# A change to a kernel

A Trainium2 kernel in raw Bass. Each change is traced through the code before it is run; then its result is given, and at the end why.

## The inputs

From the reference program:

~~~python
D_MODEL = 1024
BATCH = 1
SEQ = 512
DEPTH = 1
DEC_BATCH = 8
DEC_SEQ = 8
PAST_LEN = 4096
PAGE_SIZE = 128
N_HEADS = 8
HEAD_DIM = 64
D_ATTN = N_HEADS * HEAD_DIM
D_CONV = 512
CONV_W = 31
N_IDX_HEADS = 8
IDX_DIM = 32
TOPK_MAX = 256
D_FF = 2816
ROPE_THETA = 10000.0
EPS = 1e-6
Q_BLOCK = 128
IDX_W_SCALE = (N_IDX_HEADS * IDX_DIM) ** -0.5
SPLIT_SIZES = [D_CONV, D_CONV, D_ATTN, D_ATTN, D_ATTN, N_IDX_HEADS * IDX_DIM, IDX_DIM, N_IDX_HEADS, D_MODEL, D_MODEL]
P_IN = sum(SPLIT_SIZES)
SPLIT_AT = [int(i) for i in np.cumsum(SPLIT_SIZES)[:-1]]
kernel_name = "macaron_conv_dsa_hybrid_step"
_drawn_inputs = setup_inputs
def setup_inputs(seed: int = 0) -> dict:
    key = jax.random.key(seed)
    ks = jax.random.split(key, 32)
    n_pages = PAST_LEN // PAGE_SIZE
    n_phys = (DEC_BATCH * n_pages * 5) // 4
    def nrm(k, shape, scale):
        return jax.random.normal(k, shape, jnp.float32) * scale
    def gain(k, shape):
        return 1.0 + 0.05 * jax.random.normal(k, shape, jnp.float32)
    perm = jax.random.permutation(ks[6], n_phys)[:DEC_BATCH * n_pages]
    return {
        "x_prompt": nrm(ks[0], (BATCH, SEQ, D_MODEL), 1.0),
        "x_sample": nrm(ks[1], (DEC_BATCH, DEC_SEQ, D_MODEL), 1.0),
        "cache_k": nrm(ks[2], (DEPTH, n_phys, PAGE_SIZE, N_HEADS, HEAD_DIM), 1.0),
        "cache_v": nrm(ks[3], (DEPTH, n_phys, PAGE_SIZE, N_HEADS, HEAD_DIM), 1.0),
        "cache_idx_k": nrm(ks[4], (DEPTH, n_phys, PAGE_SIZE, IDX_DIM), 1.0),
        "state_conv": nrm(ks[5], (DEPTH, DEC_BATCH, CONV_W - 1, D_CONV), 0.5),
        "page_table": perm.reshape(DEC_BATCH, n_pages).astype(jnp.int32),
        "g_ffn1": gain(ks[7], (DEPTH, D_MODEL)),
        "w_ffn1_in": nrm(ks[8], (DEPTH, D_MODEL, 2 * D_FF), D_MODEL ** -0.5),
        "w_ffn1_out": nrm(ks[9], (DEPTH, D_FF, D_MODEL), D_FF ** -0.5),
        "g_mix": gain(ks[10], (DEPTH, D_MODEL)),
        "w_in": nrm(ks[11], (DEPTH, D_MODEL, P_IN), D_MODEL ** -0.5),
        "g_q": gain(ks[12], (DEPTH, HEAD_DIM)),
        "g_k": gain(ks[13], (DEPTH, HEAD_DIM)),
        "w_dw": nrm(ks[14], (DEPTH, CONV_W, D_CONV), CONV_W ** -0.5),
        "b_dw": nrm(ks[15], (DEPTH, D_CONV), 0.02),
        "g_cln": gain(ks[16], (DEPTH, D_CONV)),
        "b_cln": nrm(ks[17], (DEPTH, D_CONV), 0.02),
        "w_cout": nrm(ks[18], (DEPTH, D_CONV, D_MODEL), D_CONV ** -0.5),
        "w_aout": nrm(ks[19], (DEPTH, D_ATTN, D_MODEL), D_ATTN ** -0.5),
        "w_o": nrm(ks[20], (DEPTH, D_MODEL, D_MODEL), D_MODEL ** -0.5),
        "g_ffn2": gain(ks[21], (DEPTH, D_MODEL)),
        "w_ffn2_in": nrm(ks[22], (DEPTH, D_MODEL, 2 * D_FF), D_MODEL ** -0.5),
        "w_ffn2_out": nrm(ks[23], (DEPTH, D_FF, D_MODEL), D_FF ** -0.5),
    }
def setup_inputs(seed=0):
    import zlib
    import numpy as np
    out = dict(_drawn_inputs(seed))
    spreads = {}
    factors = {'g_q': 8.0, 'b_dw': 4.428, 'g_cln': 3.105, 'b_cln': 8.0, 'g_ffn2': 2.868}
    for name, (base, spread) in spreads.items():
        noise = np.random.default_rng([zlib.crc32(name.encode()), seed]).standard_normal(out[name].shape)
        drawn = base * np.exp(spread * noise) if base else spread * noise
        out[name] = __import__('jax').numpy.asarray(drawn.astype(out[name].dtype))
    for name, factor in factors.items():
        out[name] = (out[name] * factor).astype(out[name].dtype)
    return out
~~~

## The kernel

This version passes the check below. Parts that the changes do not touch are left out, as marked.

~~~python
from contextlib import ExitStack
import numpy as np
import concourse.bass as bass
from concourse import mybir
ALU = mybir.AluOpType
ACT = mybir.ActivationFunctionType
AX = mybir.AxisListType
F32 = mybir.dt.float32
F32R = mybir.dt.float32r
BF16 = mybir.dt.bfloat16
I32 = mybir.dt.int32
P = 128
D = 1024
SEQ, NSEQ, NEW = 512, 8, 8
NS = NSEQ * NEW
NT = NS + SEQ
HALF = NT // 2
KD = D // P
FF = 2816
KF = FF // P
H, HD = 8, 64
DA = H * HD
KA = DA // P
IH, ID = 8, 32
CW = 31
DC = 512
KC = DC // P
# ... lines 28 to 32 left out
EPS = 1e-6
# ... lines 34 to 48 left out
def constants():
# ... lines 50 to 56 left out
    for name, d in (("rope", HD), ("ropei", ID)):
        half = d // 2
# ... lines 59 to 61 left out
    half, seq, qry = p % 32 // 16, 2 * (p // 32) + p % 16 // 8, p % 8
# ... lines 63 to 85 left out
def hybrid_step(nc, inp, con, out):
    ctx = ExitStack()
    with ctx:
        base0 = 16512
        used = {}
        def place(off, items):
            res = []
            for name, shape, dt in items:
                size = int(np.prod(shape[1:])) * (2 if dt == BF16 else 4)
                size = (size + 31) // 32 * 32
                assert off + size <= 229344, (name, off, size)
                res.append(nc.alloc_sbuf_tensor_at(name, list(shape), dt, offset=off))
                used[name] = (off, size)
                off += size
            return res, off
        (xT, h_hi, h_lo, w_raw, w_hi, w_lo, rstd, ident, ones, g1c, gmc, g2c, causal, ptile), arena = place(base0, [
            ("xT", (P, KD, NT), F32), ("h_hi", (P, KD, NT), F32R), ("h_lo", (P, KD, NT), F32R),
            ("w_raw", (P, 2, 1024), F32), ("w_hi", (P, 2, 1024), F32R), ("w_lo", (P, 2, 1024), F32R),
            ("rstd", (P, NT), F32), ("ident", (P, P), F32), ("ones", (P, P), F32),
            ("g1c", (P, KD), F32), ("gmc", (P, KD), F32), ("g2c", (P, KD), F32), ("causal", (P, P), F32),
            ("ptile", (P, 2), I32)])
# ... lines 107 to 111 left out
        (a_hi, a_lo, silu_g, prod_t), _ = place(arena, [
            ("a_hi", (P, KF, NT), F32R), ("a_lo", (P, KF, NT), F32R), ("silu_g", (P, 2, NT), F32), ("prod_t", (P, 2, NT), F32)])
        (sq, hf, xnat), _ = place(arena, [("sq", (P, KD, NT), F32), ("hf", (P, 3, NT), F32), ("xnat", (P, TB, D), F32)])
        (vns, vnp, qTp, kTp, qTs, kTs, iT, wisc, S, attT, idxT), m1 = place(arena, [
            ("vns", (NS, DA), F32), ("vnp", (P, 4, DA), F32), ("qTp", (P, KA, SEQ), F32), ("kTp", (P, KA, SEQ), F32),
            ("qTs", (P, KA, NS), F32), ("kTs", (P, KA, NS), F32), ("iT", (P, 3, NT), F32),
            ("wisc", (P, TB, IH), F32), ("S", (P, WIDTH), F32), ("attT", (P, KA, NT), F32), ("idxT", (P, 2, NS), I32)])
        (ring,), _ = place(used["vnp"][0], [("ring", (P, RING, 1024), F32)])
        (a1h, silu1, prod1), e_ = place(used["vnp"][0], [("a1h", (P, 8, SEQ), F32R), ("silu1", (P, 2, SEQ), F32), ("prod1", (P, 2, SEQ), F32)])
        assert e_ <= used["qTs"][0]
        (a1l,), _ = place(m1, [("a1l", (P, 8, SEQ), F32R)])
        (xs, hTs, tmps), e_ = place(used["S"][0], [("xs", (NS, D), F32), ("hTs", (P, KD, NS), F32), ("tmps", (NS, 512), F32)])
        assert e_ <= used["attT"][0]
        (xnp,), _ = place(used["h_hi"][0], [("xnp", (P, 4, D), F32)])
        (sqp,), _ = place(used["h_lo"][0], [("sqp", (P, KD, SEQ), F32)])
        (hfp,), _ = place(used["w_hi"][0], [("hfp", (P, 3, SEQ), F32)])
        (sq1,), e_ = place(used["vnp"][0], [("sq1", (P, KD, SEQ), F32)])
        assert e_ <= used["qTs"][0]
        (idxs, iros, qks, rt1s, rt2s), _ = place(m1, [
            ("idxs", (NS, 1, NI), F32), ("iros", (NS, 1, 12, ID), F32), ("qks", (NS, 2, DA), F32),
            ("rt1s", (NS, 2, H, 32), F32), ("rt2s", (NS, 2, H, 32), F32)])
        (U_p, yacc), _ = place(m1, [("U_p", (P, KC, CW - 1 + SEQ), F32), ("yacc", (P, KC, NT), F32)])
        (rp,), e_ = place(used["yacc"][0], [("rp", (P, 4, SEQ), F32)])
        (idxn,), _ = place(used["yacc"][0], [("idxn", (P, 4, NI), F32)])
# ... lines 136 to 142 stand in the diff
        (ikn,), _ = place(m1, [("ikn", (P, PAGE * ID), F32)])
        (qn,), _ = place(used["kTp"][0], [("qn", (P, 4, DA), F32)])
        (rt1, rt2), _ = place(used["qTp"][0], [("rt1", (P, 4, H, 32), F32), ("rt2", (P, 4, H, 32), F32)])
        (qrep,), _ = place(used["S"][0], [("qrep", (NS, IH, 4, ID), F32)])
        (ikT, qbd, wst, relud), _ = place(m2, [
            ("ikT", (P, 2, 32, P), F32), ("qbd", (P, NSEQ, 2, P), F32), ("wst", (P, NSEQ, 2, 2, 32), F32), ("relud", (P, 4, 512), F32)])
        (a_s, aTs), _ = place(used["qbd"][0], [("a_s", (NS, FF), F32), ("aTs", (P, KF, NS), F32)])
        (hns,), _ = place(used["a_s"][0], [("hns", (NS, D), F32)])
        (EQ, CUM, SEL), _ = place(m2, [("EQ", (P, WIDTH), F32), ("CUM", (P, WIDTH), F32), ("SEL", (P, WIDTH), F32)])
        (permm, unperm, newmask, slotno, iTp, cnts, spread), lookups = place(used["attT"][0], [
            ("permm", (NS, P), F32), ("unperm", (P, NS), F32), ("newmask", (P, NS), F32), ("slotno", (NS, TOPK_S), F32),
            ("iTp", (P, 2, P), F32), ("cnts", (P, 8), F32), ("spread", (P, 2, 2, 2, 32), F32)])
        (RTi,), _ = place(used["S"][0], [("RTi", (P, 16, P), I32)])
        (adig, bdig, ohA, ohB), _ = place(m2, [
            ("adig", (P, 16, P), BF16), ("bdig", (P, 16, P), BF16), ("ohA", (P, 2, NPAGE, 16, 8), BF16), ("ohB", (P, 2, NPAGE, 16, 8), BF16)])
        (tmpi,), _ = place(used["ohA"][0], [("tmpi", (P, 16, P), I32)])
        (X, lblo, pgp), _ = place(used["ohB"][0] + used["ohB"][1], [("X", (P, NSEQ, P), F32), ("lblo", (P, 8, P), F32), ("pgp", (P, 64, 16), F32)])
        (bd,), _ = place(m2, [("bd", (P, P, 16), F32)])
        (dptb,), _ = place(used["ohA"][0] + used["tmpi"][1], [("dptb", (P, P, 16), F32)])
        (ptb, ptf, dpt, cend, prl, pgs), e_ = place(lookups, [
            ("ptb", (P, NSEQ * NPAGE), I32), ("ptf", (P, NSEQ * NPAGE), F32), ("dpt", (P, NSEQ * NPAGE), F32),
            ("cend", (P, 16), F32), ("prl", (P, 2, P), F32), ("pgs", (P, 2, NS), F32)])
        assert e_ <= used["attT"][0] + used["attT"][1]
        (kv, G, qb, kprod, sgb, U_s, nlog), _ = place(m2, [
            ("kv", (P, KV, 2, DA), F32), ("G", (P, 16, NS), F32), ("qb", (P, 4, DA), F32), ("kprod", (P, 2, DA), F32),
            ("sgb", (P, 2, NT), F32), ("U_s", (P, KC, NSEQ, CW - 1 + NEW), F32), ("nlog", (NS, H, NS), F32)])
        (L, zq), e_ = place(used["qb"][0], [("L", (NS, H, TOPK_S + NS), F32), ("zq", (P, 4, 2, 56), F32)])
        assert e_ <= used["sgb"][0]
        (pT, pnT, mz), e_ = place(used["L"][0], [("pT", (P, 2, H, NS), F32), ("pnT", (NS, H, NS), F32), ("mz", (P, 2, DA), F32)])
        assert e_ <= used["zq"][0]
        (conv_mean, ysq), _ = place(used["sgb"][0], [("conv_mean", (P, NT), F32), ("ysq", (P, KC, NT), F32)])
        (stn, unat), e_ = place(used["attT"][0], [("stn", (120, 2, DC), F32), ("unat", (P, 2, DC), F32)])
        assert e_ <= used["attT"][0] + used["attT"][1]
        (bias_new, m8, headmask, qsel), e_ = place(used["S"][0], [
            ("bias_new", (P, 3, SEQ), F32), ("m8", (P, 8), F32), ("headmask", (P, DA), F32), ("qsel", (P, 16), F32)])
        assert e_ <= used["attT"][0]
        (ropetp, ropeip, iro), e_ = place(used["attT"][0], [
            ("ropetp", (P, TB, HD), F32), ("ropeip", (P, TB, ID), F32), ("iro", (P, 4, 12, ID), F32)])
        assert e_ <= used["attT"][0] + used["attT"][1]
        (pTp, gpack), e_ = place(used["iT"][0], [("pTp", (P, 2, 4, P), F32), ("gpack", (P, KC, NS), F32)])
        assert e_ <= used["wisc"][0]
        (Lp, Pp, mzb), e_ = place(used["h_lo"][0], [("Lp", (P, 2, SEQ), F32), ("Pp", (P, 4, SEQ), F32), ("mzb", (P, 2, DA), F32)])
# ... lines 185 to 191 stand in the diff
        wi_dram = nc.dram_tensor("wi_scratch", (NS, IH), F32, kind="Internal").ap()
        gate_dram = nc.dram_tensor("gate_scratch", (8, P, 2 * NT), F32, kind="Internal").ap()
        sems = {}
        def S_(name):
            if name not in sems:
                sems[name] = ctx.enter_context(nc.semaphore(name))
            return sems[name]
# ... lines 199 to 204 left out
        UM = UA
        UO = UM + 8
        U2 = UO + 8
        C_FFN = 11 + 6
        ROOT = {"sample 1": 1, "prompt 1": 2, "sample 2": 3, "qk sample": 4, "prompt 2": 5, "q": 6, "k": 7, "conv": 8, "all 3": 9}
# ... lines 210 to 235 left out
        def pair_ps(half, m):
            return ps[:, 4 * half + 2 * m:4 * half + 2 * m + 2, 0:HALF]
        def halves(ap):
            return ap.rearrange("p (h n) -> p h n", h=2)
        win_v = inp["w_in"].rearrange("o (k p) n -> p (o k) n", p=P)
        @block.sync
        def _(sp):
            n_ring = [0]
            def stream(src):
                i = n_ring[0]
                n = src.shape[1] * src.shape[2]
                if i >= RING:
                    sp.wait_ge(S_("ring_used"), i - RING + 1)
                sp.dma_start(ring[:, i % RING, 0:n].rearrange("p (k n) -> p k n", k=src.shape[1]), src).then_inc(S_(f"ring{i % RING}"), 16)
                n_ring[0] += 1
            def load(u, src, slot, n):
                sp.wait_ge(S_("lo_ready"), u + 1)
                sp.sem_inc(S_("turns"), 1)
                dst = w_raw[:, slot, 0:n]
                sp.dma_start(dst.rearrange("p (k n) -> p k n", k=src.shape[1]), src).then_inc(S_(f"raw{slot}"), 16)
# ... lines 256 to 283 left out
            def query_load(n):
                if n >= 4:
                    sp.wait_ge(S_("kv_used"), n - 3)
                sp.dma_start(qb[:, n % 4, :], q_dram[n:n + 1, :].to_broadcast([P, DA])).then_inc(S_(f"qb{n % 4}"), 16)
            sent = [0]
            def queries(u):
                while sent[0] < NS and (u >= in_unit(9) + 4 if sent[0] < 4 else KEYS[sent[0] - 4] + 3 <= u):
                    if sent[0] == 0:
                        sp.wait_ge(S_("nat_stored"), 1)
                        sp.wait_ge(S_("idxT_ready"), 1)
# ... lines 294 to 307 left out
            def native_load(m, src, n):
                if m >= 6:
                    sp.wait_ge(S_("ring_used"), N_RING + m - 5)
                elif m in (1, 4):
                    sp.wait_ge(S_("lo_ready"), UA + (2 if m == 1 else 1))
                else:
                    sp.wait_ge(S_("unit_used"), UA + (1 if m in (0, 5) else 2))
                sp.dma_start(wn[:, SLOT[m % 6], 0:n].rearrange("p (k n) -> p k n", k=src.shape[1]), src).then_inc(S_(f"ring{(N_RING + m) % RING}"), 16)
# ... lines 316 to 319 left out
            for m in range(NB, NATIVE):
# ... lines 321 to 326 left out
                if n == 10:
                    sp.wait_ge(S_("qk_ready"), 3)
                    for b in range(4):
                        for key, src in (("k_", kn[:, b, :]), ("v_", vnp[:, b, :]), ("ik_", iro[:, b, 8, :])):
                            sp.dma_start(out[key + "prompt"][P * b:P * (b + 1)], src).then_inc(S_("kv_out"), 16)
                if n == 13:
                    sp.wait_ge(S_("kv_out"), 16 * 12)
                    for b in range(2):
                        sp.dma_start(stn[:, b, :], inp["state_conv"][0, 4 * b:4 * b + 4].rearrange("s t c -> (s t) c")).then_inc(S_("state_in"), 16)
# ... lines 336 to 349 stand in the diff
                    load(UO + 2 * i + j, vo[:, 4 * j:4 * j + 4, bass.ds(i * 256, 256)], j, 1024)
            ffn(U2, inp["w_ffn2_in"], inp["w_ffn2_out"])
            for tb in range(TB):
                sp.wait_ge(S_("y_ready"), 2 * (tb + 1))
                dst = out["y_sample"] if tb == 0 else out["y_prompt"][P * (tb - 1):P * tb]
                sp.dma_start(dst, xnat[0:NS if tb == 0 else P, tb, :]).then_inc(S_("y_out"), 16)
            sp.wait_ge(S_("y_out"), 16 * TB)
        @block.tensor
        def _(pe):
# ... lines 359 to 363 left out
            def unit(u, slot, x_hi, x_lo, kc0, nk, half, first, last, between=None):
                pe.wait_ge(S_("lo_ready"), u + 3)
                hi = w_hi[:, slot, 0:nk * 256].rearrange("p (k n) -> p k n", k=nk)
                lo = w_lo[:, slot, 0:nk * 256].rearrange("p (k n) -> p k n", k=nk)
                for m in range(2):
                    if m and between:
                        between()
                    for k in range(nk):
                        for w, x, fst in ((hi, x_hi, True), (hi, x_lo, False), (lo, x_hi, False)):
                            for hf_ in range(2):
                                mm = pe.matmul(ps[:, 4 * half + 2 * m + hf_, 0:HALF], w[:, k, m * P:(m + 1) * P],
                                               x[:, kc0 + k, hf_ * HALF:(hf_ + 1) * HALF],
                                               start=(first and k == 0 and fst), stop=(last and k == nk - 1 and w is lo))
                mm.then_inc(S_("unit_used"), 1)
            def norm_sums(n):
# ... lines 379 to 383 left out
                mm.then_inc(S_("sums_ready"), 1)
            def prompt_sums(n, bank, squares):
# ... lines 386 to 388 left out
                mm.then_inc(S_("sums_ready"), 1)
# ... lines 390 to 399 left out
            def prompt_unit(u, x_hi, x_lo, c0, kc0, nk, half, first, last):
# ... lines 401 to 408 left out
                mm.then_inc(S_("unit_used"), 1)
# ... lines 410 to 668 left out
            def mix_unit(n):
# ... lines 670 to 678 left out
                half = 1 if n in (2, 3, 6, 7) else 0
# ... lines 680 to 688 left out
            def values(b):
                g, r, a0 = b // 8, b % 8 // 2, 2 * (b % 2)
                if b % 8 < 2 and g >= 2:
                    pe.wait_ge(S_("mz_ready"), g - 1)
# ... lines 693 to 700 left out
                        if c == 1:
                            mm.then_inc(S_("pv_used"), 1)
            def group_out(g):
# ... lines 704 to 710 stand in the diff
                pe.wait_ge(S_("logits_ready"), NS + 1)
                pe.wait_ge(S_("u_ready"), 4)
                for h in range(H):
# ... lines 714 to 716 left out
            def probs_turn():
                pe.wait_ge(S_("shift_ready"), 2)
                for c in range(2):
                    for h in range(H):
                        pe.transpose(ps[:, 5 + c, h * NS:(h + 1) * NS], L[:, h, c * P:(c + 1) * P], ident[0:NS, 0:NS])
                for h in range(H):
# ... lines 723 to 732 stand in the diff
                for f in range(8):
                    if f >= 2:
                        pe.wait_ge(S_("qkT_evac"), f + 1)
                    for j in range(KA):
# ... lines 737 to 761 left out
            pe.wait_ge(S_("us_state"), 1 + 2 * KC)
            pe.wait_ge(S_("unat_evac"), 2)
            steps = [(b, h) for b in range(4) for h in range(H)]
            def plogits(i):
                b, h = steps[i]
                r = 64 * (h % 2)
                if i >= 2:
                    pe.wait_ge(S_("plog_used"), i - 1)
                pe.matmul(ps[:, i % 2, 0:P * (b + 1)], qTp[r:r + 64, h // 2, P * b:P * (b + 1)], kTp[r:r + 64, h // 2, 0:P * (b + 1)],
                          start=True, stop=True).then_inc(S_("plog_done"), 1)
            def pturn(i):
# ... lines 773 to 778 left out
                mm.then_inc(S_("pturn_done"), 1)
            def pvalue(i):
# ... lines 781 to 783 left out
                if i >= 4:
                    pe.wait_ge(S_("patt_evac"), i // 2 - 1)
                for kb in range(b + 1):
# ... lines 787 to 792 stand in the diff
                if 2 <= i <= len(steps) + 1:
                    pturn(i - 2)
                if i >= 3:
# ... lines 796 to 825 stand in the diff
            pe.wait_ge(S_("pong_free"), C_FFN + 13)
            for tb in range(TB):
                n = NS if tb == 0 else P
                c0 = 0 if tb == 0 else NS + P * (tb - 1)
# ... lines 830 to 837 left out
        def _(act):
            own = [0]
            def link(ins):
                own[0] += 1
                ins.then_inc(S_("act_own"), 1)
            def settle():
                act.wait_ge(S_("act_own"), own[0])
            def split_hi(u, slot, n=1024, k=None):
                act.wait_ge(S_(f"raw{slot}"), 16 * (k + 1))
                act.wait_ge(S_("unit_used"), u + 1)
                act.activation(w_hi[:, slot, 0:n], w_raw[:, slot, 0:n], ACT.Copy).then_inc(S_("hi_ready"), 1)
# ... lines 849 to 851 left out
            def root(n):
                act.wait_ge(S_("ms_ready"), ROOT["all 3"])
                act.activation(rstd[:, :], rstd[:, :], ACT.Sqrt).then_inc(S_("root_ready"), 1)
                for k in range(KD):
                    act.wait_ge(S_("hf_ready"), KD * n + k + 1)
                    act.activation(h_hi[:, k, :], hf[:, k % 3, :], ACT.Copy).then_inc(S_("hhi_ready"), 1)
            def ffn(u0, ping0, f):
                with act.Fori(0, FF // 256) as i:
                    h0 = u0 // 2
                    split_hi(4 * i + (u0 + 1), 1, k=2 * i + h0)
                    split_hi(4 * i + (u0 + 2), 0, k=2 * i + (h0 + 1))
                    act.wait_ge(S_("unit_used"), 4 * i + (u0 + 4))
                    act.wait_ge(S_("prod_taken"), 2 * i + (22 * f + 1))
                    for m in range(2):
                        ins = act.activation(halves(silu_g[:, m, :]), pair_ps(0, m), ACT.Silu)
                        ins.then_inc(S_("silu_ready" if m == 0 else "ping_free"), 1)
                    split_hi(4 * i + (u0 + 3), 1, k=2 * i + (h0 + 1))
                    split_hi(4 * i + (u0 + 4), 0, k=2 * i + (h0 + 2))
                for i in range(2):
                    h0 = u0 // 2 + 22
# ... lines 872 to 880 left out
            def sample_norm(n):
                act.activation(hns[:, :], xs[:, :], ACT.Square, accum_out=small[0:NS, 48:49]).then_inc(S_("ssq_ready"), 1)
                act.wait_ge(S_("ms_ready"), ROOT[f"sample {n + 1}"])
# ... lines 884 to 888 left out
            def evac_a(t):
                c = 4 if t < 5 else 2
                act.wait_ge(S_("aT_done"), t + 1)
                act.activation(aTs[:, 4 * t:4 * t + c, :], ps[:, 4 + t % 2, 0:c * NS].rearrange("p (c n) -> p c n", c=c), ACT.Copy).then_inc(S_("aT_evac"), 1)
# ... lines 893 to 897 left out
            def prompt_norm(n, h_f):
                act.wait_ge(S_("ms_ready"), ROOT[f"prompt {n + 1}"])
# ... lines 900 to 1024 left out
            for i in range(8):
# ... lines 1026 to 1037 left out
                if i == 2:
                    act.wait_ge(S_("logitsT_done"), 2)
                    act.activation(pT[:, :, :, :], ps[:, 5:7, :].rearrange("p c (h q) -> p c h q", h=H), ACT.Copy).then_inc(S_("probsT_evac"), 1)
                    act.activation(pnT[:, :, :], ps[0:NS, 7, :].rearrange("p (h q) -> p h q", h=H), ACT.Copy).then_inc(S_("probsT_evac"), 1)
# ... lines 1042 to 1058 left out
            for b in range(2):
                act.wait_ge(S_("st_done"), b + 1)
                for j in range(KC):
                    act.activation(U_s[:, j, 4 * b:4 * b + 4, 0:CW - 1], ps[:, b, j * 120:(j + 1) * 120].rearrange("p (s t) -> p s t", s=4),
                                   ACT.Copy).then_inc(S_("us_state"), 1)
            act.wait_ge(S_("unat_done"), 1)
            act.activation(unat[:, 0, :], ps[:, 2, :], ACT.Copy).then_inc(S_("unat_evac"), 1)
            act.activation(unat[0:NS, 1, :], ps[0:NS, 3, :], ACT.Copy).then_inc(S_("unat_evac"), 1)
# ... lines 1067 to 1069 left out
            def pexp(i):
                b = i // H
                nk = P * (b + 1)
                act.wait_ge(S_("plog_used"), i + 1)
                if i >= 4:
                    act.wait_ge(S_("pturn_done"), i - 3)
                act.activation(Pp[:, i % 4, 0:nk], Lp[:, i % 2, 0:nk], ACT.Exp, scale=-1.0, bias=small[:, 52 + i % 4:53 + i % 4],
                               accum_out=small[:, 56 + i % 4:57 + i % 4]).then_inc(S_("pexp_ready"), 1)
            def pscale(i):
                nk = P * (i // H + 1)
                act.wait_ge(S_("psum_ready"), i + 1)
                act.activation(Pp[:, i % 4, 0:nk], Pp[:, i % 4, 0:nk], ACT.Copy, scale=small[:, 60 + i % 4:61 + i % 4]).then_inc(S_("pprob_ready"), 1)
            def pevac(i):
                b = i // H
                act.wait_ge(S_("pturn_done"), i + 1)
# ... lines 1085 to 1088 left out
            def pout(i):
                b, hp = i // 8, (i % 8) // 2
                act.wait_ge(S_("patt_done"), i + 1)
                act.activation(attT[:, hp, NS + P * b:NS + P * (b + 1)], ps[:, 6 + i // 2 % 2, 0:P], ACT.Copy).then_inc(S_("patt_evac"), 1)
# ... lines 1093 to 1100 left out
                if i >= 3 and (i - 3) % 2 == 1:
                    pout(i - 3)
                if i % 3 != 2 and 12 + 2 * (i // 3) + i % 3 < 32:
                    fill(12 + 2 * (i // 3) + i % 3)
# ... lines 1105 to 1119 stand in the diff
            root(2)
            ffn(U2, C_FFN, 1)
        @block.vector
        def _(dve):
            own = [0]
            def link(ins):
                own[0] += 1
                ins.then_inc(S_("dve_own"), 1)
                return ins
            def settle():
                dve.wait_ge(S_("dve_own"), own[0])
            def lk(ins):
                link(ins)
                settle()
# ... lines 1134 to 1137 left out
            def norm(n, gain):
                dve.wait_ge(S_("sums_ready"), 5)
                dve.tensor_scalar(halves(rstd[:, :]), ps[:, 0:2, 0:HALF], 1.0 / D, EPS, ALU.mult, ALU.add).then_inc(S_("ms_ready"), 1)
                dve.wait_ge(S_("root_ready"), ROOT["all 3"])
                lk(dve.reciprocal(rstd[:, :], rstd[:, :]))
                def low(k):
                    dve.wait_ge(S_("hhi_ready"), KD + 1 + k + 1)
                    dve.tensor_tensor(h_lo[:, k, :], hf[:, k % 3, :], h_hi[:, k, :].bitcast(F32), ALU.subtract).then_inc(S_("h_ready"), 1)
# ... lines 1146 to 1154 left out
            def ffn(u0, f):
                with dve.Fori(0, FF // 256) as i:
                    for j in range(1, 5):
                        split_lo(4 * i + (u0 + j), j % 2)
                    dve.wait_ge(S_("unit_used"), 4 * i + (u0 + 6))
                    dve.wait_ge(S_("ping_free"), i + (C_FFN + 1))
                    for m in range(2):
                        dve.tensor_tensor(halves(prod_t[:, m, :]), halves(silu_g[:, m, :]), pair_ps(1, m), ALU.mult).then_inc(S_("prod_taken"), 1)
                    dve.wait_ge(S_("prod_taken"), 2 * i + (22 * f + 3))
                    dve.sem_inc(S_("pong_free"), 1)
                    for m in range(2):
                        dve.tensor_copy(a_hi[:, bass.ds(2 * i + m, 1), :].rearrange("p o n -> p (o n)"), prod_t[:, m, :]).then_inc(S_("ahi_ready"), 1)
# ... lines 1167 to 1172 left out
                for i in range(2):
                    for half in range(2):
# ... lines 1175 to 1177 left out
                        dve.wait_ge(S_("unit_used"), 12 * i + (u0 + 44 + 6 * half + 5 + 3))
                        for m in range(2):
                            xm = halves(xT[:, 4 * i + 2 * half + m, :])
                            ins = dve.scalar_tensor_tensor(out=xm, in0=pair_ps(half, m), scalar=0.5, in1=xm, op0=ALU.mult, op1=ALU.add)
                            ins.then_inc(S_("x_updated" if m == 0 else ("ping_free" if half == 0 else "pong_free")), 1)
            dve.sem_inc(S_("lo_ready"), 2)
            dve.sem_inc(S_("unit_used"), 2)
            dve.sem_inc(S_("merge_free"), 2)
# ... lines 1186 to 1188 left out
            dve.memset(ones[:, :], 1.0).then_inc(S_("ones_ready"), 1)
            def sample_norm(n, gain, bank):
                dve.wait_ge(S_("ssq_ready"), n + 1)
                dve.tensor_scalar(small[0:NS, 49:50], small[0:NS, 48:49], 1.0 / D, EPS, ALU.mult, ALU.add).then_inc(S_("ms_ready"), 1)
# ... lines 1193 to 1215 left out
                dve.tensor_scalar(rstd[:, NS:NT], ps[:, bank, :], 1.0 / D, EPS, ALU.mult, ALU.add).then_inc(S_("ms_ready"), 1)
# ... lines 1217 to 1239 left out
            for hf_ in range(2):
# ... lines 1241 to 1243 left out
                ins = dve.scalar_tensor_tensor(out=xh, in0=tmps[:, :], scalar=0.5, in1=xh, op0=ALU.mult, op1=ALU.add)
# ... lines 1245 to 1343 left out
            def out_add(t, cg):
                dve.wait_ge(S_("unit_used"), out_unit(t, cg) + 4)
                for m in range(2):
                    xm = xT[:, 2 * cg + m, NS:NT]
                    ins = dve.scalar_tensor_tensor(out=xm, in0=ps[:, 2 * (cg % 2) + m, :], scalar=0.5, in1=xm, op0=ALU.mult, op1=ALU.add)
# ... lines 1349 to 1457 left out
            def onehot(s):
                if s >= 2:
                    dve.wait_ge(S_("onehot_used"), s - 1)
                for d in range(16):
# ... lines 1462 to 1466 left out
                    ins = dve.tensor_scalar(ob_, b_in, float(d), pcol[:, 0:1], ALU.is_equal, ALU.mult)
# ... lines 1468 to 1501 left out
            for c in range(2):
                ins = dve.scalar_tensor_tensor(out=idxT[:, c, :].rearrange("p (s q) -> p s q", s=NSEQ), in0=pgs[:, c, :].rearrange("p (s q) -> p s q", s=NSEQ),
# ... lines 1504 to 1538 left out
            dve.tensor_scalar(rstd[:, NS:NT], ps[:, 0, :], 1.0 / D, EPS, ALU.mult, ALU.add).then_inc(S_("ms_ready"), 1)
# ... lines 1540 to 1583 left out
            def prompt_qk(w):
# ... lines 1585 to 1589 left out
                dve.wait_ge(S_("root_ready"), ROOT["qk"[w]])
# ... lines 1591 to 1609 left out
            dve.tensor_tensor(L[:, :, :], L[:, :, :], mx.unsqueeze(2).to_broadcast([NS, H, TOPK_S + NS]), ALU.subtract).then_inc(S_("shift_ready"), 1)
# ... lines 1611 to 1617 left out
            def prompt_mask(b, n, t):
# ... lines 1619 to 1622 left out
                dve.tensor_tensor_reduce(Lp[:, n % 2, 0:nk], ps[:, n % 2, 0:nk], bias, -HD ** -0.5, -TAKEN,
                                         ALU.add, ALU.min, small[:, 52 + t:53 + t]).then_inc(S_("plog_used"), 1)
# ... lines 1625 to 1627 left out
            def own_heads(g):
# ... lines 1629 to 1631 left out
                dve.tensor_tensor((mz if g < 2 else mzb)[:, g % 2, :], ps[:, 4 + g % 2, :], headmask[:, :], ALU.mult).then_inc(S_("mz_ready"), 1)
            ys = yacc[:, :, 0:NS].rearrange("p k (s t) -> p k s t", s=NSEQ)
            def conv_tap(j):
                if j:
                    settle()
                for k in range(KC):
# ... lines 1638 to 1644 left out
                    else:
                        link(dve.scalar_tensor_tensor(out=yacc[:, k, NS:NT], in0=U_p[:, k, j:j + SEQ], scalar=wj, in1=yacc[:, k, NS:NT], op0=ALU.mult, op1=ALU.add))
                        dve.scalar_tensor_tensor(out=ys[:, k], in0=U_s[:, k, :, j:j + NEW], scalar=wj, in1=ys[:, k], op0=ALU.mult, op1=ALU.add)\
                            .then_inc(S_("ln_in"), 1)
            own_heads(0)
            choose(3)
            settle()
            dve.wait_ge(S_("us_state"), 2 * KC + 1)
            dve.wait_ge(S_("kv_out"), 16 * 12)
            dve.wait_ge(S_("qkT_evac"), 10)
            for i in range(33):
                if i < 32:
                    prompt_mask(i // H, i, i % 4)
                if i < CW:
                    conv_tap(i)
                if i:
                    prompt_quotient(i - 1, (i - 1) % 4)
# ... lines 1662 to 1714 stand in the diff
                    split_lo(UO + 2 * pr + j, j % 2)
                dve.wait_ge(S_("unit_used"), UO + 2 * pr + 4)
                for m in range(2):
                    xm = halves(xT[:, 2 * pr + m, :])
                    ins = dve.tensor_tensor(xm, xm, pair_ps(pr % 2, m), ALU.add)
                    ins.then_inc(S_("x_updated" if m == 0 else "o_free"), 1)
            norm(2, g2c)
            ffn(U2, 1)
            for f in range(2 * TB):
                n = NS if f < 2 else P
                dve.wait_ge(S_("y_done"), f + 1)
                dve.tensor_copy(xnat[0:n, f // 2, 512 * (f % 2):512 * (f % 2) + 512], ps[0:n, f % 2, :]).then_inc(S_("y_ready"), 1)
        @block.gpsimd
        def _(pool):
            def split_lo(u, slot, n):
                pool.wait_ge(S_("hi_ready"), u + 1)
                pool.tensor_tensor(w_lo[:, slot, 0:n], w_raw[:, slot, 0:n], w_hi[:, slot, 0:n].bitcast(F32), ALU.subtract)\
# ... lines 1732 to 1742 left out
            for dst, name in ((gqb, "g_q"), (gkb, "g_k")):
                pool.dma_start(dst[:, :], inp[name].to_broadcast([P, HD])).then_inc(S_("gain_in"), 16)
# ... lines 1745 to 1754 left out
            pool.indirect_dma_start(ikn[:, :], None, ik_rows, bass.IndirectOffsetOnAxis(ap=ptile[:, 0:1], axis=0)).then_inc(S_("ik_in"), 16)
            pool.wait_ge(S_("ikT_evac"), 8)
            pool.indirect_dma_start(ikn[:, :], None, ik_rows, bass.IndirectOffsetOnAxis(ap=ptile[:, 1:2], axis=0)).then_inc(S_("ik_in"), 16)
# ... lines 1758 to 1800 left out
            pool.dma_start(qsel[:, :], con["qsel"]).then_inc(S_("hm_in"), 16)
            while sent[0] < NS + KV:
                gather()
            pool.wait_ge(S_("logits_ready"), NS + 1)
            pool.memset(zq[:, :, :, :], 0.0).then_inc(S_("zq_zero"), 1)
# ... lines 1806 to 1824 stand in the diff
_IN = ["x_prompt", "x_sample", "cache_k", "cache_v", "cache_idx_k", "state_conv", "page_table", "g_ffn1", "w_ffn1_in",
       "w_ffn1_out", "g_mix", "w_in", "g_q", "g_k", "w_dw", "b_dw", "g_cln", "b_cln", "w_cout", "w_aout", "w_o",
       "g_ffn2", "w_ffn2_in", "w_ffn2_out"]
_OUT = [("y_prompt", (SEQ, D), (1, SEQ, D)), ("y_sample", (NS, D), (NSEQ, NEW, D)),
        ("k_prompt", (SEQ, DA), (1, 1, SEQ, H, HD)), ("v_prompt", (SEQ, DA), (1, 1, SEQ, H, HD)),
        ("ik_prompt", (SEQ, ID), (1, 1, SEQ, ID)), ("conv_prompt", (CW - 1, DC), (1, 1, CW - 1, DC)),
        ("k_sample", (NS, DA), (1, NSEQ, NEW, H, HD)), ("v_sample", (NS, DA), (1, NSEQ, NEW, H, HD)),
        ("ik_sample", (NS, ID), (1, NSEQ, NEW, ID)), ("conv_sample", (1, NSEQ, CW - 1, DC), (1, NSEQ, CW - 1, DC))]
# ... lines 1833 to 1846 left out
    for name, shape, _ in _OUT:
# ... lines 1848 to 1851 left out
~~~

## The check

Each version is built for the chip and then run in the instruction-level simulator with its race detector on. The run must end, and the outputs must be finite and agree with the reference within bounds. A version can fail by a data race, a semaphore race, a deadlock, NaN or inf, wrong values, a read of memory that it has not written, or a refusal by the build. The simulator fills memory that was never written with NaN and refuses most reads of bytes that still belong to an earlier tile.

## Change 1, to the kernel above

~~~diff
--- before.py
+++ after.py
@@ -136,7 +136,7 @@
         m2 = m1 + 4 * 2 * NT * 4
         assert e_ <= m2
         (kn,), _ = place(used["yacc"][0], [("kn", (P, 4, DA), F32)])
-        (gate_c,), _ = place(used["h_hi"][0], [("gate_c", (P, 4, 2, NT), F32)])
+        (gate_a,), _ = place(used["h_hi"][0], [("gate_a", (P, 4, 2, NT), F32)])
         (wn,), _ = place(used["w_raw"][0], [("wn", (P, 6, 1024), F32)])
         (h32,), _ = place(used["h_lo"][0], [("h32", (P, KD, NT), F32)])
         (c_hi, c_lo), _ = place(used["h_lo"][0], [("c_hi", (P, KC, NT), F32R), ("c_lo", (P, KC, NT), F32R)])
@@ -185,7 +185,8 @@
         assert e_ <= used["w_raw"][0]
         (t_hi, t_lo), _ = place(used["vns"][0], [("t_hi", (P, KA, NT), F32R), ("t_lo", (P, KA, NT), F32R)])
         (m_hi, m_lo), _ = place(m2, [("m_hi", (P, KD, NT), F32R), ("m_lo", (P, KD, NT), F32R)])
-        (mc, gate_a), _ = place(used["kTp"][0], [("mc", (P, 2, NT), F32), ("gate_a", (P, 4, 2, NT), F32)])
+        (gate_c,), e_ = place(used["kTp"][0], [("gate_c", (P, 4, 2, NT), F32)])
+        assert e_ <= used["attT"][0]
         (ropet, ropei), _ = place(lookups, [("ropet", (P, TB, HD), F32), ("ropei", (P, TB, ID), F32)])
         ps = ctx.enter_context(nc.psum_tensor("ps", [P, 8, 512], F32))
         q_dram = nc.dram_tensor("q_scratch", (NS, DA), F32, kind="Internal").ap()
@@ -336,14 +337,15 @@
             vc = inp["w_cout"].rearrange("o (k p) n -> p (o k) n", p=P)
             va = inp["w_aout"].rearrange("o (k p) n -> p (o k) n", p=P)
             sp.wait_ge(S_("ring_used"), N_RING + 35)
-            load(UM, vc[:, :, 0:256], 0, 1024)
+            load(UM, va[:, :, 0:256], 0, 1024)
             sp.wait_ge(S_("ring_used"), N_RING + 38)
-            load(UM + 1, va[:, :, 0:256], 1, 1024)
+            load(UM + 1, va[:, :, 256:512], 1, 1024)
             sp.wait_ge(S_("gate_saved"), 16 * 9)
-            sp.dma_start(gate_c[:, :, :, :].rearrange("p i m n -> p i (m n)"), gate_dram.rearrange("(g i) p n -> g p i n", g=2)[0]).then_inc(S_("gate_c_in"), 16)
-            with sp.Fori(0, 3) as i:
-                load(2 * i + (UM + 2), vc[:, :, bass.ds(i * 256 + 256, 256)], 0, 1024)
-                load(2 * i + (UM + 3), va[:, :, bass.ds(i * 256 + 256, 256)], 1, 1024)
+            sp.dma_start(gate_a[:, :, :, :].rearrange("p i m n -> p i (m n)"), gate_dram.rearrange("(g i) p n -> g p i n", g=2)[1]).then_inc(S_("gate_a_in"), 16)
+            load(UM + 2, va[:, :, 512:768], 0, 1024)
+            load(UM + 3, va[:, :, 768:1024], 1, 1024)
+            for i in range(4):
+                load(UM + 4 + i, vc[:, :, 256 * i:256 * i + 256], i % 2, 1024)
             vo = inp["w_o"].rearrange("o (k p) n -> p (o k) n", p=P)
             with sp.Fori(0, 4) as i:
                 for j in range(2):
@@ -704,7 +706,7 @@
                 pe.wait_ge(S_("mz_ready"), g + 1)
                 own = mz if g < 2 else mzb
                 for hp in range(KA):
-                    mm = pe.matmul(ps[:, 0, hp * NS + 16 * g:hp * NS + 16 * g + 16], own[:, g % 2, hp * P:(hp + 1) * P], qsel[:, :],
+                    mm = pe.matmul(ps[:, 4, hp * NS + 16 * g:hp * NS + 16 * g + 16], own[:, g % 2, hp * P:(hp + 1) * P], qsel[:, :],
                                    start=True, stop=True, skip_group_check=True)
                 mm.then_inc(S_("att_group"), 1)
             def logits_turn():
@@ -723,10 +725,10 @@
                     mm = pe.transpose(ps[0:NS, 7, h * NS:(h + 1) * NS], L[:, h, TOPK_S:TOPK_S + NS], ident[0:NS, 0:NS])
                 mm.then_inc(S_("logitsT_done"), 1)
             def new_values():
-                pe.wait_ge(S_("plog_used"), 32)
+                pe.wait_ge(S_("mz_ready"), 3)
                 for h in range(H):
                     r = 64 * (h % 2)
-                    pe.matmul(ps[r:r + 64, 0, 256 + (h // 2) * NS:256 + (h // 2 + 1) * NS], vns[:, h * HD:(h + 1) * HD], pnT[:, h, :],
+                    pe.matmul(ps[r:r + 64, 4, 256 + (h // 2) * NS:256 + (h // 2 + 1) * NS], vns[:, h * HD:(h + 1) * HD], pnT[:, h, :],
                               start=True, stop=True, skip_group_check=True)
             def qk_turn():
                 pe.wait_ge(S_("qk_ready"), 3)
@@ -787,6 +789,12 @@
                     mm = pe.matmul(ps[r:r + 64, 6 + i // 2 % 2, 0:P], vnp[:, kb, h * HD:(h + 1) * HD], pTp[:, i % 2, kb, :],
                                    start=(kb == 0), stop=(kb == b))
                 mm.then_inc(S_("patt_done"), 1)
+            def conv_sums(st, x):
+                for k in range(KC):
+                    pe.wait_ge(S_("ln_in"), KC * st + k + 1)
+                    for hf_ in range(2):
+                        mm = pe.matmul(ps[:, hf_, 0:HALF], ones[:, :], x[:, k, hf_ * HALF:(hf_ + 1) * HALF], start=(k == 0), stop=(k == KC - 1))
+                mm.then_inc(S_("sums_ready"), 1)
             for i in range(len(steps) + 3):
                 if i < len(steps):
                     plogits(i)
@@ -796,30 +804,32 @@
                     pvalue(i - 3)
                 if i % 3 != 2 and i < 33:
                     values(10 + 2 * (i // 3) + i % 3)
-            pe.wait_ge(S_("patt_evac"), 16)
-            new_values()
-            for g in range(4):
-                group_out(g)
-            for st in range(2):
-                for k in range(KC):
-                    pe.wait_ge(S_("ln_in"), KC * st + k + 1)
-                    for hf_ in range(2):
-                        mm = pe.matmul(ps[:, (1, 6)[st] + hf_, 0:HALF], ones[:, :], (ysq if st else yacc)[:, k, hf_ * HALF:(hf_ + 1) * HALF],
-                                       start=(k == 0), stop=(k == KC - 1))
-                mm.then_inc(S_("sums_ready"), 1)
-            pe.wait_ge(S_("atts_evac"), 1)
-            pe.wait_ge(S_("c_ready"), KC)
-            pe.wait_ge(S_("t_ready"), KA)
-            with pe.Fori(0, 4) as i:
-                pe.wait_ge(S_("merge_free"), 2 * i + 1)
-                unit(2 * i + UM, 0, c_hi, c_lo, 0, 4, 0, True, True)
-                pe.wait_ge(S_("merge_free"), 2 * i + 2)
-                unit(2 * i + (UM + 1), 1, t_hi, t_lo, 0, 4, 1, True, True)
-            pe.wait_ge(S_("m_ready"), KD + 1)
+                if i == 32:
+                    new_values()
+                    for g in range(3):
+                        group_out(g)
+                if i == 33:
+                    pe.wait_ge(S_("plog_used"), 32)
+                    conv_sums(0, yacc)
+            group_out(3)
+            conv_sums(1, ysq)
+            for v in range(KD):
+                if v == 0:
+                    pe.wait_ge(S_("t_ready"), KA)
+                    pe.wait_ge(S_("patt_evac"), 16)
+                if v == 1:
+                    pe.wait_ge(S_("ms_ready"), ROOT["conv"])
+                if v == 4:
+                    pe.wait_ge(S_("c_ready"), KC)
+                pe.wait_ge(S_("merge_free"), v + 1)
+                unit(UM + v, v % 2, t_hi if v < 4 else c_hi, t_lo if v < 4 else c_lo, 0, 4, 1 - v % 2, True, True)
+            pe.wait_ge(S_("merge_free"), KD + 1)
+            pe.wait_ge(S_("m_ready"), 5)
             with pe.Fori(0, 2) as i:
                 for half in range(2):
                     pe.wait_ge(S_("o_free"), 2 * i + (half + 1))
                     unit(4 * i + (UO + 2 * half), 0, m_hi, m_lo, 0, 4, half, True, False)
+                    pe.wait_ge(S_("m_ready"), KD + 1)
                     unit(4 * i + (UO + 2 * half + 1), 1, m_hi, m_lo, 4, 4, half, False, True)
             norm_sums(2)
             ffn(1, U2, C_FFN - 1, C_FFN - 1, KD)
@@ -1105,15 +1115,31 @@
             for k in range(KC):
                 act.wait_ge(S_("xc_ready"), k + 1)
                 act.activation(ysq[:, k, :], yacc[:, k, :], ACT.Square).then_inc(S_("ln_in"), 1)
+            act.wait_ge(S_("atts_evac"), 1)
+            act.wait_ge(S_("patt_evac"), 16)
+            for k in range(KA):
+                act.activation(t_hi[:, k, :], attT[:, k, :], ACT.Copy).then_inc(S_("thi_ready"), 1)
+            def merge_hi(u):
+                split_hi(u, u % 2, k=u // 2)
             act.wait_ge(S_("ms_ready"), ROOT["conv"])
             act.activation(rstd[:, :], rstd[:, :], ACT.Sqrt).then_inc(S_("root_ready"), 1)
+            merge_hi(UM + 2)
+            act.wait_ge(S_("pturn_done"), 32)
+            act.wait_ge(S_("att_group"), 4)
             for k in range(KC):
                 act.wait_ge(S_("xc_ready"), KC + k + 1)
                 act.activation(yacc[:, k, :], yacc[:, k, :], ACT.Silu, bias=bcln[:, k:k + 1]).then_inc(S_("swish_ready"), 1)
-            h0 = UM // 2
+                act.wait_ge(S_("swish_ready"), k + 1)
+                act.activation(c_hi[:, k, :], yacc[:, k, :], ACT.Copy).then_inc(S_("chi_ready"), 1)
+            merge_hi(UM + 3)
+            merge_hi(UM + 4)
+            merge_hi(UM + 5)
+            for v in range(4):
+                merge_hi(UM + 6 + v)
+                for m in range(2):
+                    act.wait_ge(S_("merge_step"), 2 * v + m + 1)
+                    act.activation(m_hi[:, 2 * v + m, :], gate_c[:, v, m, :], ACT.Copy).then_inc(S_("mhi_ready"), 1)
             for j in range(2, 9):
-                split_hi(UM + j, j % 2, k=h0 + j // 2)
-            for j in range(1, 9):
                 split_hi(UO + j, j % 2, k=(UO + j) // 2)
             act.wait_ge(S_("o_free"), 2 + 4)
             squares(2)
@@ -1662,53 +1688,56 @@
                 if i in (9, 21):
                     own_heads(1 if i == 9 else 2)
             own_heads(3)
-            dve.wait_ge(S_("att_group"), 4)
-            lk(dve.tensor_copy(attT[:, :, 0:NS], ps[:, 0, 0:KA * NS].rearrange("p (k q) -> p k q", k=KA)))
-            dve.tensor_tensor(attT[:, :, 0:NS], attT[:, :, 0:NS], ps[:, 0, KA * NS:2 * KA * NS].rearrange("p (k q) -> p k q", k=KA), ALU.add)\
-                .then_inc(S_("atts_evac"), 1)
             dve.wait_ge(S_("gate_saved"), 16 * 9)
             dve.wait_ge(S_("sums_ready"), 3)
             mu = conv_mean[:, :]
-            lk(dve.tensor_scalar(halves(mu), ps[:, 1:3, 0:HALF], 1.0 / DC, None, ALU.mult))
+            lk(dve.tensor_scalar(halves(mu), ps[:, 0:2, 0:HALF], 1.0 / DC, None, ALU.mult))
             for k in range(KC):
                 dve.tensor_tensor(yacc[:, k, :], yacc[:, k, :], mu, ALU.subtract).then_inc(S_("xc_ready"), 1)
+            dve.wait_ge(S_("att_group"), 4)
+            lk(dve.tensor_copy(attT[:, :, 0:NS], ps[:, 4, 0:KA * NS].rearrange("p (k q) -> p k q", k=KA)))
+            dve.tensor_tensor(attT[:, :, 0:NS], attT[:, :, 0:NS], ps[:, 4, KA * NS:2 * KA * NS].rearrange("p (k q) -> p k q", k=KA), ALU.add)\
+                .then_inc(S_("atts_evac"), 1)
+            for k in range(KA):
+                dve.wait_ge(S_("thi_ready"), k + 1)
+                dve.tensor_tensor(t_lo[:, k, :], attT[:, k, :], t_hi[:, k, :].bitcast(F32), ALU.subtract).then_inc(S_("t_ready"), 1)
             dve.wait_ge(S_("sums_ready"), 4)
-            dve.tensor_scalar(halves(rstd[:, :]), ps[:, 6:8, 0:HALF], 1.0 / DC, EPS, ALU.mult, ALU.add).then_inc(S_("ms_ready"), 1)
+            dve.tensor_scalar(halves(rstd[:, :]), ps[:, 0:2, 0:HALF], 1.0 / DC, EPS, ALU.mult, ALU.add).then_inc(S_("ms_ready"), 1)
             dve.wait_ge(S_("ms_ready"), ROOT["conv"])
             dve.wait_ge(S_("root_ready"), ROOT["conv"])
             lk(dve.reciprocal(rstd[:, :], rstd[:, :]))
+            dve.wait_ge(S_("xc_ready"), KC)
             for k in range(KC):
                 dve.scalar_tensor_tensor(out=yacc[:, k, :], in0=yacc[:, k, :], scalar=gcln[:, k:k + 1], in1=rstd[:, :], op0=ALU.mult, op1=ALU.mult)\
                     .then_inc(S_("xc_ready"), 1)
-            dve.wait_ge(S_("patt_evac"), 16)
-            for k in range(KA):
-                lk(dve.tensor_copy(t_hi[:, k, :], attT[:, k, :]))
-                dve.tensor_tensor(t_lo[:, k, :], attT[:, k, :], t_hi[:, k, :].bitcast(F32), ALU.subtract).then_inc(S_("t_ready"), 1)
-            dve.wait_ge(S_("gate_c_in"), 16)
-            dve.wait_ge(S_("gate_in"), 16)
-            with dve.Fori(0, 4) as i:
-                dve.wait_ge(S_("unit_used"), 2 * i + (UM + 3))
+            def gate(v):
+                g = gate_a[:, v, :, :] if v < 4 else gate_c[:, v - 4, :, :]
+                if v % 4 == 0:
+                    dve.wait_ge(S_("gate_c_in" if v else "gate_a_in"), 16)
+                dve.wait_ge(S_("unit_used"), UM + v + 3)
                 for m in range(2):
-                    dve.tensor_tensor(halves(mc[:, m, :]), halves(gate_c[:, bass.ds(i, 1), m, :].rearrange("p o n -> p (o n)")), pair_ps(0, m), ALU.mult)\
-                        .then_inc(S_("mc_part" if m == 0 else "merge_free"), 1)
-                dve.wait_ge(S_("unit_used"), 2 * i + (UM + 4))
-                ga = [gate_a[:, bass.ds(i, 1), m, :].rearrange("p o n -> p (o n)") for m in range(2)]
-                for m in range(2):
-                    dve.tensor_tensor(halves(ga[m]), halves(ga[m]), pair_ps(1, m), ALU.mult)\
-                        .then_inc(S_("mc_part" if m == 0 else "merge_free"), 1)
-                dve.wait_ge(S_("merge_free"), 2 * i + 4)
-                dve.wait_ge(S_("mc_part"), 2 * i + 2)
-                for m in range(2):
-                    dve.tensor_tensor(mc[:, m, :], mc[:, m, :], ga[m], ALU.add).then_inc(S_("merge_step"), 1)
-                dve.wait_ge(S_("merge_step"), 4 * i + 2)
-                mh = [m_hi[:, bass.ds(2 * i + m, 1), :].rearrange("p o n -> p (o n)") for m in range(2)]
-                ml = [m_lo[:, bass.ds(2 * i + m, 1), :].rearrange("p o n -> p (o n)") for m in range(2)]
-                for m in range(2):
-                    dve.tensor_copy(mh[m], mc[:, m, :]).then_inc(S_("merge_step"), 1)
-                dve.wait_ge(S_("merge_step"), 4 * i + 4)
-                for m in range(2):
-                    dve.tensor_tensor(ml[m], mc[:, m, :], mh[m].bitcast(F32), ALU.subtract).then_inc(S_("m_ready"), 1)
-                dve.wait_ge(S_("m_ready"), 2 * i + 3)
+                    ins = dve.tensor_tensor(halves(g[:, m, :]), halves(g[:, m, :]), pair_ps(1 - v % 2, m), ALU.mult)
+                    if m == 0:
+                        link(ins)
+                    else:
+                        ins.then_inc(S_("merge_free"), 1)
+                if v >= 4:
+                    dve.wait_ge(S_("merge_free"), v + 3)
+                    settle()
+                    for m in range(2):
+                        dve.tensor_tensor(g[:, m, :], g[:, m, :], gate_a[:, v - 4, m, :], ALU.add).then_inc(S_("merge_step"), 1)
+                    for m in range(2):
+                        dve.wait_ge(S_("mhi_ready"), 2 * (v - 4) + m + 1)
+                        dve.tensor_tensor(m_lo[:, 2 * (v - 4) + m, :], g[:, m, :], m_hi[:, 2 * (v - 4) + m, :].bitcast(F32), ALU.subtract)\
+                            .then_inc(S_("m_ready"), 1)
+            gate(0)
+            for k in range(KC):
+                dve.wait_ge(S_("chi_ready"), k + 1)
+                dve.tensor_tensor(c_lo[:, k, :], yacc[:, k, :], c_hi[:, k, :].bitcast(F32), ALU.subtract).then_inc(S_("c_ready"), 1)
+                if k == 1:
+                    gate(1)
+            for v in range(2, KD):
+                gate(v)
             dve.wait_ge(S_("lo_ready"), UO + 3)
             for pr in range(4):
                 for j in (1, 2):
@@ -1806,19 +1835,12 @@
             while sent[0] < 2 * NS:
                 gather()
             gates = gate_dram.rearrange("(g i) p n -> g p i n", g=2)
-            pool.wait_ge(S_("pturn_done"), 32)
-            pool.wait_ge(S_("att_group"), 4)
-            for k in range(KC):
-                pool.wait_ge(S_("swish_ready"), k + 1)
-                pool.tensor_copy(c_hi[:, k, :], yacc[:, k, :]).then_inc(S_("chi_ready"), 1)
-                pool.wait_ge(S_("chi_ready"), k + 1)
-                pool.tensor_tensor(c_lo[:, k, :], yacc[:, k, :], c_hi[:, k, :].bitcast(F32), ALU.subtract).then_inc(S_("c_ready"), 1)
             pool.wait_ge(S_("lo_ready"), UM + 2)
             pool.wait_ge(S_("ring_used"), N_RING + NATIVE)
             for u in range(UM, UO + 1):
-                if u == UM + 1:
-                    pool.wait_ge(S_("t_ready"), KA)
-                    pool.dma_start(gate_a[:, :, :, :].rearrange("p i m n -> p i (m n)"), gates[1]).then_inc(S_("gate_in"), 16)
+                if u == UM + 2:
+                    pool.wait_ge(S_("att_group"), 4)
+                    pool.dma_start(gate_c[:, :, :, :].rearrange("p i m n -> p i (m n)"), gates[0]).then_inc(S_("gate_c_in"), 16)
                 split_lo(u, u % 2, 1024)
             pool.wait_ge(S_("state_kept"), 16)
             pool.wait_ge(S_("unat_out"), 32)
~~~

### Trace

1. The diff, hunk by hunk.
- `gate_a` now lies over `h_hi`; it was `gate_c`.
- `gate_c` now lies over `kTp`; `mc` is gone.
- sync: `va` is loaded for UM..UM+3, `vc` for UM+4..UM+7; `gate_a_in` is new.
- `group_out` and `new_values` move from bank 0 to bank 4; `new_values` waits `mz_ready` 3.
- `conv_sums` (banks 0, 1), its calls inside and after the prompt loop, the loop over v with half `1 - v % 2`, and new `merge_free`/`m_ready` waits before the UO units.
- scalar: `t_hi`, `c_hi`, `m_hi` copies and `merge_hi`.
- vector: reordered tail, `gate(v)`, `c_lo`.
- gpsimd: c split removed, `gate_c` DMA at u == UM+2 after `att_group` 4.

2. Does `gate_c` land on live bytes? Its size is 4*2*576*4 = 18432. From `kTp`: 8192 + 1024 + 1024 + 6912 + 160 (TB = 5, from the five blocks of y) = 17312, so it runs 1120 bytes into S, over `bias_new`. The DMA waits `att_group` 4, which needs `mz_ready` 4 from `own_heads(3)`, after every `prompt_mask`; the PE's `plogits` and `pvalue` precede `group_out(3)`. `kTp`, `pTp` and `bias_new` are finished with by then. Closed. The new assert bounds it below `attT`.

3. Is that DMA's read of `gate_dram` ordered after the saves? The removed wait `t_ready` KA followed vector's `gate_saved` wait. `att_group` 4 needs only `own_heads(3)`, issued before that wait. The storing lines and any earlier wait on them are left out, so this is possible but undecided.

4. Is bank 4 free for `new_values` at i = 32? `values` reaches b = 31 at i = 31 (10 + 20 + 1), group 3. `own_heads(g)` reads bank 4 + g%2, so group 2 was the last reader of bank 4 and `mz_ready` 3 covers it. `group_out(0..2)` needs `mz_ready` at most 3. Columns 0..255 and 256..511 are disjoint and each matmul is a lone start/stop, so the bit clearing that the Trainium skill's PSUM page describes cannot harm a later accumulation here.

5. `conv_sums(0, yacc)` at i = 33 writes banks 0 and 1 after `plog_used` 32, the last logits read; `ln_in` 4 comes from tap 30. Vector reaches both without waiting on this matmul: `pexp(31)` itself waits only for `plog_used` 32 and `pturn_done` 28, the latter issued at i = 29. `conv_sums(1, ysq)` waits `ln_in` 5, which follows `xc_ready` 1, which follows the settled mean read of banks 0:2. No conflict and no cycle.

6. t split: `t_hi` and `t_lo` cover 18432 bytes, exactly `vns` + `vnp` + `qTp`. Scalar waits `atts_evac` 1 and `patt_evac` 16; PE reads of all three precede `att_group` 4. `t_lo` waits `thi_ready` k+1. Sound.

7. Merge units, first trips. `dve.sem_inc(S_("merge_free"), 2)` primes 2. v = 0 writes half 1 (banks 4..7) after `t_ready` KA and `patt_evac` 16, so bank 4 and banks 6, 7 have been read. v = 1 writes half 0 after `ms_ready` 8, the sums read of banks 0 and 1. v = 2 writes half 1 with `merge_free` 3, reached by `gate(0)`, which reads `pair_ps(1, m)`. In general v needs `gate(v-2)`, which has the same half.

8. Progress of the splits: `unit_used` is primed 2, so `split_hi(u)` waits for unit u-2. `merge_hi(UM+2)` needs unit UM, which needs only `t_ready` and earlier splits. `merge_hi(UM+5)` needs unit UM+3, whose `merge_free` 4 is `gate(1)`; `gate(1)` runs after `chi_ready` 2, already issued by scalar. `gate(4)` onward alternates with scalar's `merge_step` waits in matching order: 1, 2, ..., 8. No deadlock appears.

9. Last trips. v = 6 writes half 1, read by `gate(6)`. v = 7 writes half `1 - 7 % 2` = 0, banks 0..3, read by `gate(7)` through `pair_ps(1 - v % 2, m)` = `pair_ps(0, m)`. After the loop the PE executes `pe.wait_ge(S_("merge_free"), KD + 1)`, which is 9. The count is 2 + 7 = 9 when `gate(6)` has multiplied; `gate(7)` brings it to 10. The internal wait `merge_free` v+3 in `gate` confirms this: 10 for v = 7.

10. Which banks come next? The first UO unit has i = 0, half = 0: `unit(UO, 0, m_hi, m_lo, 0, 4, half, True, False)` writes banks 0..3 with start set. That is the half holding unit UM+7's product. Does another wait cover `gate(7)`? 
- `m_ready` 5: the removed vector wait `2 * i + 3` after 2i+2 increments shows a prime of 1, so 5 means `gate(4)` and `gate(5)`. 
- `o_free` 1: scalar's `2 + 4` against four increments shows a prime of 2, so 1 is already met. 
- `lo_ready` UO+3: gpsimd's `split_lo(UO)` needs scalar's `split_hi(UO)`, at v = 2 of its last loop, issued before `merge_step` 5 and needing only unit UM+6. 
- The wait for `m_ready` KD+1 comes after this first unit.
None depends on `gate(7)`.

11. Timing of the overlap: `gate(7)` can start only after unit UM+7's increment and after vector finishes `gate(6)`'s adds and two subtractions, which wait on scalar copies. The PE, having finished unit UM+7, is free to go straight to bank 0 with start. So the write of banks 0..3 and vector's read of the same banks are unordered. The Trainium skill's PSUM page says that a TensorE write and a VectorE read of one bank and quadrant at once is a collision, and that nothing arbitrates.

12. Weighing. The layouts, the bank 4 move and the split handshakes hold. The `gate_dram` read is undecided by printed lines. The printed, schedule-independent fault is the missing order between `gate(7)`'s reads of half 0 and unit UO's writes: `merge_free` 9 guards the other half. Lost products would also give wrong values, but the race detector should report the unordered access first. The forecast is a data race in PSUM.

Verdict before the run: it fails with a data race (chance of passing: 6 in 100).

### Result

The version failed with a data race.

~~~text
PsumBankConflict: PSUM bank conflict (core 0): DVE READ(ps) and the earlier PE WRITE(ps) both use PSUM bank 0, partitions 0-31, and nothing orders them: the earlier instruction is PE instruction #3716 and engine DVE is only synchronized with PE instructions through #3711.
Prior Instruction I-5524 :  PE Matmult out=[dt.float32@ps_set:[[4096, 128], [1, 288]]] in=[dt.float32r@m_hi_193_set:[[4608, 128], [1, 288]], dt.float32r@w_lo_54_set:[[2048, 128], [1, 128]]] start_tensor_calc=False stop_tensor_calc=False tile_size=(128, 128) tile_position=(0, 0) 
Current Instruction I-10416 : DVE TensorTensor wait:S[unit_used]>=78 out=[dt.float32@gate_c_195_set+3456:[[4608, 128], [1, 576]]] in=[dt.float32@gate_c_195_set+3456:[[4608, 128], [1, 576]], dt.float32@ps_set:[[4096, 128], [512, 2], [1, 288]]] op=AluOpType.mult  update:S[dve_own]++1
~~~

## Trying a fix

Steps 9 to 11 found this fault. The DVE line's `unit_used` 78 and `gate_c` offset 3456 are `gate(7)`, m = 0; PE #3716 is unit UO's bank 0 matmul, beyond DVE's #3711. The PE wait must be `merge_free` 10, two primed plus eight gates.

~~~diff
--- before.py
+++ after.py
@@ -824,5 +824,5 @@
                 pe.wait_ge(S_("merge_free"), v + 1)
                 unit(UM + v, v % 2, t_hi if v < 4 else c_hi, t_lo if v < 4 else c_lo, 0, 4, 1 - v % 2, True, True)
-            pe.wait_ge(S_("merge_free"), KD + 1)
+            pe.wait_ge(S_("merge_free"), KD + 2)
             pe.wait_ge(S_("m_ready"), 5)
             with pe.Fori(0, 2) as i:
~~~

Count 10 comes only from the second product of `gate(7)`, and DVE's `unit_used` 78 wait precedes both products, so unit UO's start follows every read of banks 0 to 3. No cycle appears: `gate(7)` needs unit UM+7 and the scalar copies, none of which needs unit UO. The `gate_c` DMA of step 3 ran before the failure without a report. What remains is mostly unchanged code after the merge, a small risk of a hidden fault. Chance of passing: 91 in 100.

The patched version passed the check.

The run confirms that `merge_free` 10 orders unit UO's first write after both products of `gate(7)`; the patched version was not run on a chip. The patch cures the fault. It removes the overlap of unit UO's first matmuls with `gate(7)`'s products, which was the fault; `gate(7)`'s adds and subtractions may still overlap them. The first try's "must be `merge_free` 10" is too strong: the old wait for `m_ready` KD+1 before the first UO unit would cover `gate(7)`'s products too, and exchanging the halves in the UO units and in `pair_ps(pr % 2, m)` is another place to mend.

## Why change 1 failed

The deciding rule is in the message, and the Trainium skill's PSUM page agrees: TensorE writing and VectorE reading one bank and quadrant together collide.

The old kernel ran `pe.wait_ge(S_("m_ready"), KD + 1)` before the first UO unit, and that count came only after the last merge step had read its banks. The change lowered that first wait to 5.

A chip could be harmed, by a collision or by a lost product.

The trace in hindsight. The forecast was right. Step 9 counted `merge_free` 9 as met by `gate(6)`, and step 10 decided the case by finding that the first UO unit writes half 0 and that no other wait covers `gate(7)`. Step 11 named the same pair as the message.

Step 3 left the `gate_dram` read undecided because the storing lines are left out. The patched version keeps that DMA and its `att_group` 4 wait, and the checker found no race in it. Step 2 called the bytes under `gate_c` finished without naming `gpack`, which also lies in `iT`; the lines that use it are left out, and the patched version keeps that placement.

To carry over. When merge units swap PSUM halves, work out which half the last unit leaves unread, and count whether the waits before the next phase's first write to that half cover that last reader or only the one before it.
